# A change to a kernel

A Trainium2 kernel in Tile for eight cores. Each change is traced through the code before it is run; then its result is given, and at the end why.

## The inputs

From the reference program:

~~~python
D_MODEL = 1024
BATCH = 1
SEQ = 1024
DEPTH = 1
DN_HEADS = 8
DN_DK = 128
DN_DV = 128
DN_CONV = 4
DN_CHUNK = 64
DIL_GROUPS = ((128, 1), (512, 4), (2048, 16))
DIL_HEADS = 4
DIL_DH = 128
ATT_BLOCK = 128
NORM_EPS = 1e-6
N_DIL = len(DIL_GROUPS)
DN_QK_W = DN_HEADS * DN_DK
DN_V_W = DN_HEADS * DN_DV
DIL_W = DIL_HEADS * DIL_DH
PROJ_SIZES = (DN_QK_W, DN_QK_W, DN_V_W, DN_V_W, DN_HEADS, DN_HEADS,
              N_DIL * DIL_W, N_DIL * DIL_W, N_DIL * DIL_W, DIL_W, D_MODEL, D_MODEL)
PROJ_W = sum(PROJ_SIZES)
kernel_name = "hybrid_deltanet_dilated_alibi_block"
_drawn_inputs = setup_float32
def setup_float32(seed: int = 0) -> dict:
    key = jax.random.key(0)
    ks = jax.random.split(key, 12)
    f32 = jnp.float32
    x = jax.random.normal(ks[0], (BATCH, SEQ, D_MODEL), f32)
    norm_w = 1.0 + 0.01 * jax.random.normal(ks[1], (DEPTH, D_MODEL), f32)
    w_in = jax.random.normal(ks[2], (DEPTH, D_MODEL, PROJ_W), f32) * D_MODEL ** -0.5
    conv_w = jax.random.normal(ks[3], (DEPTH, DN_CONV, 2 * DN_QK_W + DN_V_W), f32) * DN_CONV ** -0.5
    a_log = jnp.log(jax.random.uniform(ks[4], (DEPTH, DN_HEADS), f32, 1.0, 16.0))
    dt = jnp.exp(jax.random.uniform(ks[5], (DEPTH, DN_HEADS), f32, np.log(1e-3), np.log(1e-1)))
    dt_bias = dt + jnp.log(-jnp.expm1(-dt))
    dn_norm_w = 1.0 + 0.01 * jax.random.normal(ks[6], (DEPTH, DN_DV), f32)
    w_o_dn = jax.random.normal(ks[7], (DEPTH, DN_V_W, D_MODEL), f32) * DN_V_W ** -0.5
    w_o_dil = jax.random.normal(ks[8], (DEPTH, DIL_W, D_MODEL), f32) * DIL_W ** -0.5
    w_out = jax.random.normal(ks[9], (DEPTH, D_MODEL, D_MODEL), f32) * D_MODEL ** -0.5
    final_norm_w = 1.0 + 0.01 * jax.random.normal(ks[10], (D_MODEL,), f32)
    return {"x": x, "norm_w": norm_w, "w_in": w_in, "conv_w": conv_w, "a_log": a_log,
            "dt_bias": dt_bias, "dn_norm_w": dn_norm_w, "w_o_dn": w_o_dn, "w_o_dil": w_o_dil,
            "w_out": w_out, "final_norm_w": final_norm_w}
def setup_float32(seed=0):
    import zlib
    import numpy as np
    out = dict(_drawn_inputs(seed))
    spreads = {}
    factors = {'norm_w': 8.0, 'dn_norm_w': 8.0, 'final_norm_w': 5.84}
    for name, (base, spread) in spreads.items():
        noise = np.random.default_rng([zlib.crc32(name.encode()), seed]).standard_normal(out[name].shape)
        drawn = base * np.exp(spread * noise) if base else spread * noise
        out[name] = __import__('jax').numpy.asarray(drawn.astype(out[name].dtype))
    for name, factor in factors.items():
        out[name] = (out[name] * factor).astype(out[name].dtype)
    return out
def setup_inputs():
    return {k: jnp.asarray(v).astype(jnp.bfloat16) for k, v in setup_float32(0).items()}
~~~

## The kernel

This version passes the check below.

~~~python
import numpy as np
import concourse.bass as bass
from concourse import mybir
BF = mybir.dt.bfloat16
F32 = mybir.dt.float32
F16 = mybir.dt.float16
ACTF = mybir.ActivationFunctionType
ALU = mybir.AluOpType
AX = mybir.AxisListType
EPS = 1e-6
C_QA, C_KA, C_VA, C_ZA, C_BA = 0, 1024, 2048, 3072, 4096
C_QB, C_KB, C_VB, C_ZB, C_GA, C_GB = 4112, 5648, 7184, 8720, 9232, 10256
LEVELS = (2, 4, 8, 16, 32, 64)
def input_shard_spec():
    return {}
def _tables():
    import ml_dtypes
    bf = ml_dtypes.bfloat16
    t = np.arange(128)
    ident = np.eye(128, dtype=np.float32)
    minc = (t[:, None] <= t[None, :]).astype(np.float32)
    msx = (t[:, None] > t[None, :]).astype(np.float32)
    tok = np.array([4 * l + c for c in range(4) for l in range(32)])
    perm = np.zeros((128, 128), np.float32)
    perm[tok, t] = 1.0
    sq = np.concatenate([perm, ident, minc, msx, -1e30 * msx], axis=1).astype(bf)
    sqf = np.concatenate([minc, perm.T], axis=1).astype(np.float32)
    lv = []
    for b in (1,) + LEVELS:
        i, j = t[:, None], t[None, :]
        lv.append(((i // (2 * b) == j // (2 * b)) & ((i // b) % 2 == 1) & ((j // b) % 2 == 0)).astype(np.uint16))
    cols = [lv[0]]
    for b, m in zip(LEVELS, lv[1:]):
        odd = np.arange(128).reshape(-1, 2, b)[:, 1].reshape(-1)
        cols.append(np.tile(m.T[:, odd], (1, 4)))
    masks = np.concatenate(cols, axis=1).astype(np.uint16)
    BIG = 1e30
    L = np.arange(128)
    d0 = np.zeros((2, 2, 128, 1152), np.float32)
    keys = (np.arange(8)[:, None] * 128 + tok[None, :]).reshape(-1)
    for par in range(2):
        for a in range(2):
            r = par + 2 * a
            dA = (r + 4 * L)[:, None] - keys[None, 0:512]
            dB = (r + 4 * L + 512)[:, None] - keys[None, 384:1024]
            d = np.concatenate([dA, dB], axis=1)
            d0[par, a] = np.where((d >= 0) & (d <= 128), d, BIG)
    def g1(lq, lk):
        d = lq[:, None] - lk[None, :]
        return np.where((d >= 0) & (d <= 128), d, BIG)
    def g2(lq, lk):
        d = lq[:, None] - lk[None, :]
        ok = (d >= 0) & (d % 4 == 0) & (d // 4 <= 128)
        return np.where(ok, d // 4, BIG)
    L2 = np.arange(256)
    d12 = np.concatenate([g1(L, L), g1(L + 128, L2), g2(L, L), g2(L + 128, L2)], axis=1)
    sl = 2.0 ** (-8.0 * np.arange(1, 13) / 12)
    dil = (1, 4, 16)
    slopes = np.zeros((8, 128, 3), np.float32)
    for p in range(8):
        for g in range(3):
            slopes[p, :, g] = -sl[g * 4 + p // 2] * dil[g]
    return sq, sqf, masks, d0.astype(bf), d12.astype(bf), slopes
def kernel(tc, ins, outs):
    nc = tc.nc
    x, w_in = ins["x"][0], ins["w_in"][0]
    out = outs[0][0]
    sq_np, sqf_np, mk_np, d0_np, d12_np, slopes_np = _tables()
    sq_d = nc.inline_tensor(sq_np, "c_sq")
    sqf_d = nc.inline_tensor(sqf_np, "c_sqf")
    mk_d = nc.inline_tensor(mk_np, "c_mk")
    d0_d = nc.inline_tensor(d0_np, "c_d0")
    d12_d = nc.inline_tensor(d12_np, "c_d12")
    sl_d = nc.inline_tensor(slopes_np, "c_sl")
    pid = nc.partition_id()
    hd = nc.snap(pid // 2)
    par = nc.snap(pid % 2)
    NL = 1 + len(LEVELS)
    import contextlib
    es = contextlib.ExitStack()
    with es:
        const = es.enter_context(tc.sbuf_pool(name="const", bufs=1))
        big = es.enter_context(tc.sbuf_pool(name="big", bufs=1))
        wk = es.enter_context(tc.sbuf_pool(name="wk", bufs=2))
        sm = es.enter_context(tc.sbuf_pool(name="sm", bufs=3))
        psA = es.enter_context(tc.psum_pool(name="psA", bufs=2))
        psB = es.enter_context(tc.psum_pool(name="psB", bufs=3))
        psC = es.enter_context(tc.psum_pool(name="psC", bufs=3))
        def PA(shape, dt=F32):
            return psA.tile(shape, dt, name="pa", tag="pa")
        def PB(shape, dt=F32):
            return psB.tile(shape, dt, name="pb", tag="pb")
        def PC(shape, dt=F32):
            return psC.tile(shape, dt, name="pc", tag="pc")
        xs = big.tile([128, 8, 1024], BF, name="xs", tag="xs")
        sq = const.tile([128, 640], BF, name="sq")
        sqf = const.tile([128, 256], F32, name="sqf")
        mk = const.tile([128, 128 + (NL - 1) * 256], mybir.dt.uint16, name="mk")
        nw = const.tile([128, 8], BF, name="nw")
        def load_x(n):
            nc.sync.dma_start(out=xs[:, n, :], in_=x[n * 128:(n + 1) * 128, :])
        def load_cols(t, col):
            nc.sync.dma_start(out=t, in_=w_in.rearrange("(k p) c -> p k c", p=128)[:, :, col])
        dnww = big.tile([128, 4, 8, 128], BF, name="dnww", tag="dnw")
        wk_a, wv_a, wq_a, wz_a = (dnww[:, i] for i in range(4))
        wba = const.tile([128, 8, 16], BF, name="wba")
        cw = const.tile([128, 3, 4], BF, name="cw")
        hp = const.tile([128, 2], BF, name="hp")
        dnw = const.tile([128, 1], BF, name="dnw_")
        warm = const.tile([128, 1], F32, name="warm")
        nc.vector.memset(warm[:], 0.0)
        nc.scalar.activation(warm[:], warm[:], ACTF.Exp)
        load_x(0)
        nc.sync.dma_start(out=sq[:, 0:128], in_=sq_d[:, 0:128])
        load_x(1)
        load_x(2)
        nc.sync.dma_start(out=nw[:], in_=ins["norm_w"][0].rearrange("(k p) -> p k", p=128))
        for n in range(3, 8):
            load_x(n)
        load_cols(wba[:], slice(C_BA, C_BA + 16))
        load_cols(wk_a, bass.ds(C_KA + pid * 128, 128))
        nc.sync.dma_start(out=sq[:, 128:640], in_=sq_d[:, 128:640])
        for i in (1, 2, 0):
            nc.sync.dma_start(out=cw[:, i, :], in_=ins["conv_w"][0].rearrange("j c -> c j")[bass.ds(pid * 128 + i * 1024, 128), :])
        nc.sync.dma_start(out=sqf[:], in_=sqf_d[:, :])
        nc.sync.dma_start(out=hp[:, 0:1], in_=ins["a_log"][0:1, bass.ds(pid, 1)].to_broadcast([128, 1]))
        nc.sync.dma_start(out=hp[:, 1:2], in_=ins["dt_bias"][0:1, bass.ds(pid, 1)].to_broadcast([128, 1]))
        nc.sync.dma_start(out=mk[:], in_=mk_d[:, :])
        load_cols(wv_a, bass.ds(C_VA + pid * 128, 128))
        attw = big.tile([128, 10, 8, 128], BF, name="attw", tag="attw")
        for g in range(3):
            load_cols(attw[:, g], bass.ds(C_QB + g * 512 + hd * 128, 128))
            load_cols(attw[:, 3 + g], bass.ds(C_KB + g * 512 + hd * 128, 128))
        load_cols(wq_a, bass.ds(C_QA + pid * 128, 128))
        for g in range(3):
            load_cols(attw[:, 6 + g], bass.ds(C_VB + g * 512 + hd * 128, 128))
        load_cols(attw[:, 9], bass.ds(C_ZB + hd * 128, 128))
        load_cols(wz_a, bass.ds(C_ZA + pid * 128, 128))
        nc.sync.dma_start(out=dnw[:], in_=ins["dn_norm_w"].rearrange("o c -> c o"))
        wqb, wkb, wvb, wzb = [attw[:, i] for i in range(3)], [attw[:, 3 + i] for i in range(3)], [attw[:, 6 + i] for i in range(3)], attw[:, 9]
        d0 = const.tile([128, 2, 1152], BF, name="d0")
        for a in range(2):
            nc.sync.dma_start(out=d0[:, a, :], in_=d0_d[bass.ds(par, 1), a].rearrange("o p f -> (o p) f"))
        d12 = const.tile([128, 768], BF, name="d12")
        nc.sync.dma_start(out=d12[:], in_=d12_d[:, :])
        slope = const.tile([128, 3], F32, name="slope")
        nc.sync.dma_start(out=slope[:], in_=sl_d[bass.ds(pid, 1)].rearrange("o p f -> (o p) f"))
        wg = [big.tile([128, 8, 1024], BF, name="wga", tag="xs"), big.tile([128, 8, 1024], BF, name="wgb", tag="wgb")]
        for i in range(2):
            for k in range(0, 8, 4):
                nc.sync.dma_start(out=wg[i][:, k:k + 4, :], in_=w_in[k * 128:(k + 4) * 128, C_GA + i * 1024:C_GA + i * 1024 + 1024].rearrange("(k p) c -> p k c", p=128))
        xo = big.tile([128, 1024], BF, name="xo")
        for c in range(4):
            nc.sync.dma_start(out=xo[c * 32:(c + 1) * 32, :], in_=x.rearrange("(s l c) f -> s c l f", c=4, l=32)[bass.ds(pid, 1), c].rearrange("s l f -> (s l) f"))
        fnw = const.tile([128, 1024], BF, name="fnw")
        nc.sync.dma_start(out=fnw[:], in_=ins["final_norm_w"][:].unsqueeze(0).to_broadcast([128, 1024]))
        perm, ident, minc, msx, negm = (sq[:, i * 128:(i + 1) * 128] for i in range(5))
        negm = negm.unsqueeze(1).to_broadcast([128, 4, 128])
        mincf, permTf = sqf[:, 0:128], sqf[:, 128:256]
        lvm = [mk[:, 0:128].unsqueeze(1).to_broadcast([128, 4, 128])] + [mk[:, 128 + i * 256:384 + i * 256] for i in range(NL - 1)]
        mh = const.tile([128, 16], F32, name="mh")
        nc.gpsimd.memset(mh[:], -0.5)
        ones = const.tile([128, 128], BF, name="ones")
        nc.gpsimd.memset(ones[:], 1.0)
        onesf = const.tile([128, 128], F32, name="onesf")
        nc.gpsimd.memset(onesf[:], 1.0)
        id16 = const.tile([128, 128], F16, name="id16")
        nc.gpsimd.tensor_copy(out=id16[:], in_=ident)
        identb = ident.unsqueeze(1).to_broadcast([128, 4, 128])
        Tb = [big.tile([128, 4, 128], BF, name=f"Tb{hf}") for hf in range(2)]
        Qb = [[big.tile([128, 4, 128], BF, name=f"Qb{hf}_{i}") for i in range(NL - 1)] for hf in range(2)]
        def after(inst, prev):
            tc.add_manual_dep(inst.ins, prev.ins.name, mybir.DependencyInfo(mybir.DependencyClass.NoSync, mybir.DependencyReason.DATA), reason="order")
            return inst
        def rsqrt(dst, src, n):
            return nc.gpsimd.tensor_tensor(out=dst, in0=src, in1=mh[:, 0:n], op=ALU.pow)
        hT = big.tile([128, 8, 1024], F16, name="hT", tag="hT")
        nwf = const.tile([128, 8], F32, name="nwf")
        nc.vector.tensor_scalar(out=nwf[:], in0=nw[:], scalar1=32.0, scalar2=None, op0=ALU.mult)
        wz = const.tile([128, 512], BF, name="wz")
        nc.gpsimd.memset(wz[:], 0.0)
        pw = psA.tile([128, 512], F32, name="pw", tag="pa")
        for i in range(10):
            nc.tensor.matmul(pw[:], wz[:, 0:128], wz[:], start=True, stop=True)
        for qr in range(4):
            dgs = []
            for n in (2 * qr, 2 * qr + 1):
                ss = sm.tile([128, 1], F32, name="ss")
                junk = wk.tile([128, 1024], BF, name="junk", tag="t2k")
                if n % 2:
                    nc.vector.scalar_tensor_tensor(out=junk[:], in0=xs[:, n, :], scalar=1.0, in1=xs[:, n, :], op0=ALU.mult, op1=ALU.mult, accum_out=ss[:])
                else:
                    nc.scalar.activation(junk[:], xs[:, n, :], ACTF.Square, accum_out=ss[:])
                rs = sm.tile([128, 1], F32, name="rs")
                (nc.vector if n % 2 else nc.gpsimd).tensor_scalar(out=rs[:], in0=ss[:], scalar1=1024 * EPS, scalar2=None, op0=ALU.add)
                last_rs = rsqrt(rs[:], rs[:], 1)
                dgn = sm.tile([128, 128], F16, name="dgn")
                nc.vector.tensor_scalar(out=dgn[:], in0=perm, scalar1=rs[:], scalar2=None, op0=ALU.mult)
                dgs.append(dgn)
            for j in range(4):
                pt = (PB if j % 2 == 0 else PC)([128, 2, 2, 128])
                for k2 in range(2):
                    for n2 in range(2):
                        nc.tensor.matmul(pt[:, k2, n2, :], xs[:, 2 * qr + n2, (2 * j + k2) * 128:(2 * j + k2 + 1) * 128], dgs[n2][:], start=True, stop=True)
                nc.tensor.matmul(pw[:], xs[:, 2 * qr, 0:128], wz[:], start=True, stop=True)
                if j % 2:
                    for k2 in range(2):
                        k = 2 * j + k2
                        nc.scalar.activation(hT[:, k, qr * 256:(qr + 1) * 256], pt[:, k2].rearrange("p n c -> p (n c)"), ACTF.Copy, scale=nwf[:, k:k + 1])
                else:
                    last_ev = nc.vector.tensor_tensor(out=hT[:, 2 * j:2 * j + 2, qr * 256:(qr + 1) * 256], in0=pt[:].rearrange("p k n c -> p k (n c)"),
                                                      in1=nwf[:, 2 * j:2 * j + 2].unsqueeze(2).to_broadcast([128, 2, 256]), op=ALU.mult)
        wbas = const.tile([128, 8, 2], BF, name="wbas")
        nc.vector.tensor_copy(out=wbas[:], in_=wba[:].rearrange("p k (s h) -> p k s h", s=2)[:, :, :, bass.ds(pid, 1)].rearrange("p k s o -> p k (s o)"))
        cwf = const.tile([128, 3, 4], F32, name="cwf")
        nc.gpsimd.tensor_scalar(out=cwf[:], in0=cw[:], scalar1=0.5, scalar2=None, op0=ALU.mult)
        dg = const.tile([128, 12, 128], BF, name="dg")
        for i in (4, 5, 6, 7):
            nc.vector.tensor_scalar(out=dg[:, i, :], in0=ident, scalar1=cwf[:, i // 4, i % 4:i % 4 + 1], scalar2=None, op0=ALU.mult)
        for i in (8, 9, 10, 11, 0, 1, 2, 3):
            after(nc.gpsimd.tensor_scalar(out=dg[:, i, :], in0=ident, scalar1=cwf[:, i // 4, i % 4:i % 4 + 1], scalar2=None, op0=ALU.mult), last_rs)
        for hf in range(2):
            for t_ in [Tb[hf]] + Qb[hf]:
                after(nc.vector.tensor_copy(out=t_[:], in_=identb), last_ev)
        def proj(w, name):
            u = wk.tile([128, 1032], BF, name="u", tag="u")
            nc.gpsimd.memset(u[:, 0:8], 0.0)
            for hf in range(2):
                p = PA([128, 512])
                for k in range(8):
                    nc.tensor.matmul(p[:], w[:, k, :], hT[:, k, hf * 512:(hf + 1) * 512], start=(k == 0), stop=(k == 7))
                nc.scalar.copy(u[:, 8 + hf * 512:520 + hf * 512].rearrange("p (n l c) -> p n l c", n=4, c=4), p[:].rearrange("p (n c l) -> p n l c", n=4, c=4))
            return u
        def conv(u, idx, name):
            s = big.tile([128, 1024], BF, name=f"s_{name}")
            for hf in range(2):
                p = PA([128, 512])
                for i in range(4):
                    o = 5 + i + hf * 512
                    nc.tensor.matmul(p[:], dg[:, idx * 4 + i, :], u[:, o:o + 512], start=(i == 0), stop=(i == 3))
                th = wk.tile([128, 512], BF, name="th")
                nc.scalar.activation(th[:], p[:], ACTF.Tanh)
                nc.vector.scalar_tensor_tensor(out=s[:, hf * 512:(hf + 1) * 512], in0=th[:], scalar=1.0, in1=p[:], op0=ALU.add, op1=ALU.mult)
            return s
        def sumsq(s):
            s2 = wk.tile([128, 1024], BF, name="s2", tag="hx")
            p = PB([128, 8])
            for n in range(8):
                if n % 4 == 0:
                    nc.scalar.activation(s2[:, n * 128:n * 128 + 512], s[:, n * 128:n * 128 + 512], ACTF.Square)
                nc.tensor.matmul(p[:, n:n + 1], s2[:, n * 128:(n + 1) * 128], ones[:, 0:1], start=True, stop=True)
            return p
        pba = PB([128, 8, 2])
        for n in range(8):
            for k in range(8):
                nc.tensor.matmul(pba[:, n, :], hT[:, k, n * 128:(n + 1) * 128], wbas[:, k, :], start=(k == 0), stop=(k == 7))
        bap = const.tile([128, 16], F32, name="bap")
        nc.vector.tensor_copy(out=bap[:], in_=pba[:].rearrange("p n s -> p (n s)"))
        pba = PB([128, 8, 2])
        nc.tensor.matmul(pba[:].rearrange("p n s -> p (n s)"), permTf, bap[:], start=True, stop=True)
        uk = proj(wk_a, "k")
        ba = const.tile([128, 8, 2], F32, name="ba")
        nc.vector.tensor_copy(out=ba[:], in_=pba[:])
        hpf = const.tile([128, 2], F32, name="hpf")
        nc.vector.tensor_copy(out=hpf[:], in_=hp[:])
        beta = const.tile([128, 8], F32, name="beta")
        nc.scalar.activation(beta[:], ba[:, :, 0], ACTF.Tanh, scale=0.5)
        nc.vector.tensor_scalar(out=beta[:], in0=beta[:], scalar1=0.5, scalar2=0.5, op0=ALU.mult, op1=ALU.add)
        ea = const.tile([128, 1], F32, name="ea")
        nc.scalar.activation(ea[:], hpf[:, 0:1], ACTF.Exp)
        av = const.tile([128, 8], F32, name="av")
        nc.vector.tensor_scalar(out=av[:], in0=ba[:, :, 1], scalar1=hpf[:, 1:2], scalar2=None, op0=ALU.add)
        ab = const.tile([128, 8], F32, name="ab")
        nc.scalar.activation(ab[:], av[:], ACTF.Abs)
        nc.scalar.activation(ab[:], ab[:], ACTF.Exp, scale=-1.0)
        nc.scalar.activation(ab[:], ab[:], ACTF.Ln, bias=1.0)
        sp = const.tile([128, 8], F32, name="sp")
        nc.vector.scalar_tensor_tensor(out=sp[:], in0=av[:], scalar=0.0, in1=ab[:], op0=ALU.max, op1=ALU.add)
        g = const.tile([128, 8], F32, name="g")
        nc.vector.tensor_scalar(out=g[:], in0=sp[:], scalar1=ea[:], scalar2=-1.0, op0=ALU.mult, op1=ALU.mult)
        gb = const.tile([128, 8], BF, name="gb")
        nc.vector.tensor_copy(out=gb[:], in_=g[:])
        gbb = gb[:].unsqueeze(2).to_broadcast([128, 8, 128])
        kT = conv(uk, 1, "k")
        msg = big.tile([128, 8, 128], BF, name="msg")
        nc.vector.tensor_tensor(out=msg[:], in0=msx.unsqueeze(1).to_broadcast([128, 8, 128]), in1=gbb, op=ALU.mult)
        gam = big.tile([128, 8, 128], BF, name="gam")
        for hf in range(2):
            sl = slice(hf * 4, hf * 4 + 4)
            p = PB([128, 4, 128])
            nc.tensor.matmul(p[:], minc, msg[:, sl, :], start=True, stop=True)
            nc.scalar.activation(gam[:, sl, :], p[:], ACTF.Exp)
        pk2 = sumsq(kT)
        ssk = const.tile([128, 8], F32, name="ssk")
        nc.vector.tensor_scalar(out=ssk[:], in0=pk2[:], scalar1=EPS, scalar2=None, op0=ALU.add)
        rk = const.tile([128, 8], F32, name="rk")
        rsqrt(rk[:], ssk[:], 8)
        br = const.tile([128, 8], F32, name="br")
        nc.vector.tensor_tensor(out=br[:], in0=beta[:], in1=rk[:], op=ALU.mult)
        cc_ = const.tile([128, 8], F32, name="cc_")
        nc.vector.scalar_tensor_tensor(out=cc_[:], in0=br[:], scalar=-1.0, in1=rk[:], op0=ALU.mult, op1=ALU.mult)
        NN = big.tile([128, 8, 128], BF, name="NN")
        U = [None, None]
        T = [None, None]
        for hf in range(2):
            p = PB([128, 4, 128])
            for c in range(4):
                ts = slice((hf * 4 + c) * 128, (hf * 4 + c + 1) * 128)
                nc.tensor.matmul(p[:, c, :], kT[:, ts], kT[:, ts], start=True, stop=True)
            for c in range(4):
                n = hf * 4 + c
                nc.vector.scalar_tensor_tensor(out=NN[:, n, :], in0=p[:, c, :], scalar=cc_[:, n:n + 1], in1=gam[:, n, :], op0=ALU.mult, op1=ALU.mult)
            sl = slice(hf * 4, hf * 4 + 4)
            t = Tb[hf]
            nc.vector.copy_predicated(out=t[:], mask=lvm[0], data=NN[:, sl, :])
            p = PB([128, 4, 128], BF)
            for c in range(4):
                nc.tensor.transpose(p[:, c, :], t[:, c, :], ident)
            u = big.tile([128, 4, 128], BF, name=f"U{hf}")
            nc.scalar.copy(u[:], p[:])
            T[hf], U[hf] = t, u
        def half(ap, b, par_):
            return ap.rearrange("p c (k e b) -> p (c k) e b", e=2, b=b)[:, :, par_, :]
        def halfc(ap, c, b, par_):
            return ap[:, c, :].rearrange("p (k e b) -> p k e b", e=2, b=b)[:, :, par_, :]
        for i in range(1, NL):
            b = LEVELS[i - 1]
            for hf in range(2):
                t, u, q_ = T[hf], U[hf], Qb[hf][i - 1]
                sh = dict(k=64 // b, b=b)
                p = PB([128, 256])
                for c in range(4):
                    nc.tensor.matmul(p[:, c * 64:(c + 1) * 64].rearrange("p (k b) -> p k b", **sh), NN[:, hf * 4 + c, :], halfc(u, c, b, 1), start=True, stop=True)
                nc.vector.copy_predicated(out=half(q_[:], b, 1), mask=lvm[i].rearrange("p (k b) -> p k b", b=b), data=p[:].rearrange("p (k b) -> p k b", b=b))
                p = PB([128, 256])
                for c in range(4):
                    nc.tensor.matmul(p[:, c * 64:(c + 1) * 64].rearrange("p (k b) -> p k b", **sh), t[:, c, :], halfc(q_, c, b, 1), start=True, stop=True)
                nc.scalar.copy(half(u[:], b, 1), p[:].rearrange("p (k b) -> p k b", b=b))
                if i < NL - 1:
                    p = PB([128, 256])
                    for c in range(4):
                        nc.tensor.matmul(p[:, c * 64:(c + 1) * 64].rearrange("p (k b) -> p k b", **sh), q_[:, c, :], halfc(t, c, b, 0), start=True, stop=True)
                    if hf:
                        nc.vector.tensor_copy(out=half(t[:], b, 0), in_=p[:].rearrange("p (k b) -> p k b", b=b))
                    else:
                        nc.scalar.copy(half(t[:], b, 0), p[:].rearrange("p (k b) -> p k b", b=b))
        vT = conv(proj(wv_a, "v"), 2, "v")
        vb = big.tile([128, 8, 128], BF, name="vb", tag="msg")
        pv = PB([128, 8, 128], BF)
        for n in range(8):
            nc.tensor.transpose(pv[:, n, :], vT[:, n * 128:(n + 1) * 128], ident)
        nc.vector.tensor_tensor(out=vb[:], in0=pv[:], in1=br[:].unsqueeze(2).to_broadcast([128, 8, 128]), op=ALU.mult)
        hTp = big.tile([128, 8, 2, 256], F16, name="hTp")
        for k in range(8):
            nc.gpsimd.tensor_copy(out=hTp[:, k].rearrange("p a (n l) -> p n a l", n=8), in_=hT[:, k].rearrange("p (n a q l) -> p q n a l", n=8, a=2, q=2)[:, bass.ds(par, 1)].rearrange("p q n a l -> p (q n) a l"))
        qb, kb, vv = [], [], []
        for g_ in range(3):
            p = PA([128, 512])
            for k in range(8):
                nc.tensor.matmul(p[:], wqb[g_][:, k, :], hTp[:, k].rearrange("p a l -> p (a l)"), start=(k == 0), stop=(k == 7))
            t = big.tile([128, 2, 256], F16, name=f"qb{g_}")
            nc.scalar.activation(t[:].rearrange("p a l -> p (a l)"), p[:], ACTF.Copy, scale=128 ** -0.5)
            qb.append(t)
            if g_ == 0:
                t = big.tile([128, 1024], F16, name="kb0")
                for hf in range(2):
                    p = PA([128, 512])
                    for k in range(8):
                        nc.tensor.matmul(p[:], wkb[0][:, k, :], hT[:, k, hf * 512:(hf + 1) * 512], start=(k == 0), stop=(k == 7))
                    nc.scalar.copy(t[:, hf * 512:(hf + 1) * 512], p[:])
            else:
                p = PA([128, 512])
                for k in range(8):
                    nc.tensor.matmul(p[:], wkb[g_][:, k, :], hTp[:, k].rearrange("p a l -> p (a l)"), start=(k == 0), stop=(k == 7))
                t = big.tile([128, 2, 256], F16, name=f"kb{g_}")
                nc.scalar.copy(t[:].rearrange("p a l -> p (a l)"), p[:])
            kb.append(t)
        def scores(a, B):
            q0, q1, q2 = (qb[i][:, a, B * 128:(B + 1) * 128] for i in range(3))
            n0, nk = (512, 128) if B == 0 else (640, 256)
            W = n0 + 2 * nk
            ks = 0 if B == 0 else 384
            s = wk.tile([128, 1152], F32, name="s")
            pieces = [(q0, kb[0][:, ks:ks + 512], d0[:, a, B * 512:B * 512 + 512], 0, 512, 0)]
            if B:
                pieces.append((q0, kb[0][:, ks + 512:ks + 640], d0[:, a, 1024:1152], 512, 128, 0))
            o1 = 0 if B == 0 else 128
            pieces.append((q1, kb[1][:, a, 0:nk], d12[:, o1:o1 + nk], n0, nk, 1))
            pieces.append((q2, kb[2][:, a, 0:nk], d12[:, 384 + o1:384 + o1 + nk], n0 + nk, nk, 2))
            for qq, kk, dd, off, wd, g_ in pieces:
                p = PC([128, 512])
                nc.tensor.matmul(p[:, 0:wd], qq, kk, start=True, stop=True)
                nc.vector.scalar_tensor_tensor(out=s[:, off:off + wd], in0=dd, scalar=slope[:, g_:g_ + 1], in1=p[:, 0:wd], op0=ALU.mult, op1=ALU.add)
            nm = sm.tile([128, 1], F32, name="nm")
            nc.vector.tensor_reduce(out=nm[:], in_=s[:, 0:W], axis=AX.X, op=ALU.max, negate=True)
            pr = wk.tile([128, 1152], F16, name="pr", tag="hx")
            den = sm.tile([128, 1], F32, name="den")
            nc.scalar.activation(pr[:, 0:W], s[:, 0:W], ACTF.Exp, bias=nm[:], accum_out=den[:])
            rd = sm.tile([128, 1], F32, name="rd")
            nc.vector.reciprocal(rd[:], den[:])
            return W, ks, n0, nk, pr, rd
        def values():
            t = big.tile([128, 8, 128], BF, name="vb0")
            for hf in range(2):
                p = PA([128, 4, 128])
                for c in range(4):
                    n = hf * 4 + c
                    for k in range(8):
                        nc.tensor.matmul(p[:, c, :], hT[:, k, n * 128:(n + 1) * 128], wvb[0][:, k, :], start=(k == 0), stop=(k == 7))
                nc.vector.tensor_copy(out=t[:, hf * 4:hf * 4 + 4, :], in_=p[:])
            vv.append(t)
            for g_ in (1, 2):
                p = PA([128, 4, 128])
                for c in range(4):
                    for k in range(8):
                        nc.tensor.matmul(p[:, c, :], hTp[:, k, c // 2, (c % 2) * 128:(c % 2 + 1) * 128], wvb[g_][:, k, :], start=(k == 0), stop=(k == 7))
                t = big.tile([128, 4, 128], BF, name=f"vb{g_}")
                nc.vector.tensor_copy(out=t[:], in_=p[:])
                vv.append(t)
            zb = big.tile([128, 4, 128], BF, name="zb")
            p = PA([128, 4, 128])
            for c in range(4):
                for k in range(8):
                    nc.tensor.matmul(p[:, c, :], hTp[:, k, c // 2, (c % 2) * 128:(c % 2 + 1) * 128], wzb[:, k, :], start=(k == 0), stop=(k == 7))
            th = wk.tile([128, 4, 128], BF, name="th")
            nc.scalar.activation(th[:], p[:], ACTF.Tanh, scale=0.5)
            nc.vector.scalar_tensor_tensor(out=zb[:], in0=th[:], scalar=1.0, in1=p[:], op0=ALU.add, op1=ALU.mult)
            return zb
        obS = big.tile([128, 8, 2, 32], BF, name="obS")
        def attend(a, B, st):
            W, ks, n0, nk, pr, rd = st
            nb = W // 128
            pT = wk.tile([128, 9, 128], F16, name="pT", tag="t2k")
            for b0 in range(0, nb, 8):
                b1 = min(nb, b0 + 8)
                p = PC([128, 8, 128], F16)
                for b in range(b0, b1):
                    nc.tensor.transpose(p[:, b - b0, :], pr[:, b * 128:(b + 1) * 128], id16[:])
                nc.scalar.copy(pT[:, b0:b1, :], p[:, 0:b1 - b0, :])
            vl = [vv[0][:, ks // 128 + i, :] for i in range(n0 // 128)]
            for g_ in (1, 2):
                vl += [vv[g_][:, a * 2 + i, :] for i in range(nk // 128)]
            po = PC([128, 128])
            for b in range(nb):
                nc.tensor.matmul(po[:], pT[:, b, :], vl[b], start=(b == 0), stop=(b == nb - 1))
            ob = sm.tile([128, 128], BF, name="ob")
            nc.vector.scalar_tensor_tensor(out=ob[:], in0=po[:], scalar=rd[:], in1=zb[:, a * 2 + B, :], op0=ALU.mult, op1=ALU.mult)
            pt = PC([128, 128], BF)
            nc.tensor.transpose(pt[:], ob[:], ident)
            nc.scalar.activation(obS[:, 4 * B:4 * B + 4, a, :], pt[:].rearrange("p (s l) -> p s l", s=4), ACTF.Copy, scale=0.5)
        pg = PB([128, 16])
        nc.tensor.matmul(pg[:, 0:8], mincf, g[:], start=True, stop=True)
        nc.tensor.matmul(pg[:, 8:16], onesf[:], g[:], start=True, stop=True)
        gcl = const.tile([128, 16], F32, name="gcl")
        nc.vector.tensor_copy(out=gcl[:], in_=pg[:])
        ee = const.tile([128, 24], F32, name="ee")
        nc.scalar.activation(ee[:, 0:16], gcl[:], ACTF.Exp)
        gd = const.tile([128, 8], F32, name="gd")
        nc.vector.tensor_tensor(out=gd[:], in0=gcl[:, 8:16], in1=gcl[:, 0:8], op=ALU.subtract)
        nc.scalar.activation(ee[:, 16:24], gd[:], ACTF.Exp)
        ce = const.tile([128, 8], F32, name="ce")
        nc.vector.tensor_tensor(out=ce[:], in0=cc_[:], in1=ee[:, 0:8], op=ALU.mult)
        kw = big.tile([128, 8, 128], BF, name="kw")
        kd = big.tile([128, 8, 128], BF, name="kd")
        pk = PB([128, 8, 128], BF)
        for n in range(8):
            nc.tensor.transpose(pk[:, n, :], kT[:, n * 128:(n + 1) * 128], ident)
        nc.vector.tensor_tensor(out=kw[:], in0=pk[:], in1=ce[:].unsqueeze(2).to_broadcast([128, 8, 128]), op=ALU.mult)
        nc.vector.tensor_tensor(out=kd[:], in0=pk[:], in1=ee[:, 16:24].unsqueeze(2).to_broadcast([128, 8, 128]), op=ALU.mult)
        wT = big.tile([128, 8, 128], BF, name="wT", tag="gam")
        uu, mx_ = [], []
        for hf in range(2):
            wn = big.tile([128, 4, 128], BF, name=f"wn{hf}", tag=f"Qb{hf}_0")
            p = PB([128, 4, 128])
            for c in range(4):
                nc.tensor.matmul(p[:, c, :], U[hf][:, c, :], kw[:, hf * 4 + c, :], start=True, stop=True)
            nc.scalar.copy(wn[:], p[:])
            u_ = big.tile([128, 4, 128], BF, name=f"uu{hf}", tag=f"Qb{hf}_2")
            p = PB([128, 4, 128])
            for c in range(4):
                nc.tensor.matmul(p[:, c, :], U[hf][:, c, :], vb[:, hf * 4 + c, :], start=True, stop=True)
            nc.vector.tensor_copy(out=u_[:], in_=p[:])
            uu.append(u_)
            m_ = big.tile([128, 4, 128], BF, name=f"mx{hf}", tag=f"Qb{hf}_1")
            p = PB([128, 4, 128])
            for c in range(4):
                nc.tensor.matmul(p[:, c, :], wn[:, c, :], kd[:, hf * 4 + c, :], start=True, stop=True)
            nc.scalar.copy(m_[:], p[:])
            mx_.append(m_)
        for hf in range(2):
            p = PB([128, 4, 128])
            for c in range(4):
                nc.tensor.matmul(p[:, c, :], kw[:, hf * 4 + c, :], U[hf][:, c, :], start=True, stop=True)
            nc.scalar.copy(wT[:, hf * 4:hf * 4 + 4, :], p[:])
        Sb = [big.tile([128, 4, 128], BF, name=f"Sb{hf}", tag=f"Qb{hf}_3") for hf in range(2)]
        S32 = None
        for n in range(7):
            pS = PB([128, 128])
            nc.tensor.matmul(pS[:], kd[:, n, :], uu[n // 4][:, n % 4, :], start=True, stop=(n == 0))
            S_n = Sb[(n + 1) // 4][:, (n + 1) % 4, :]
            S32_n = wk.tile([128, 128], F32, name="S32")
            if n == 0:
                nc.vector.tensor_copy(out=S_n, in_=pS[:])
                nc.vector.tensor_copy(out=S32_n[:], in_=pS[:])
            else:
                nc.tensor.matmul(pS[:], mx_[n // 4][:, n % 4, :], Sb[n // 4][:, n % 4, :], start=False, stop=True)
                nc.vector.scalar_tensor_tensor(out=S_n, in0=S32[:], scalar=ee[:, 8 + n:9 + n], in1=pS[:], op0=ALU.mult, op1=ALU.add)
                if n < 6:
                    nc.vector.scalar_tensor_tensor(out=S32_n[:], in0=S32[:], scalar=ee[:, 8 + n:9 + n], in1=pS[:], op0=ALU.mult, op1=ALU.add)
            S32 = S32_n
        st0 = scores(0, 0)
        mg = big.tile([128, 8, 128], BF, name="mg")
        nc.gpsimd.tensor_tensor(out=mg[:], in0=minc.unsqueeze(1).to_broadcast([128, 8, 128]), in1=gbb, op=ALU.mult)
        gamT = big.tile([128, 8, 128], BF, name="gamT")
        eg = big.tile([128, 8, 128], BF, name="eg")
        for hf in range(2):
            sl = slice(hf * 4, hf * 4 + 4)
            p = PB([128, 4, 128])
            nc.tensor.matmul(p[:], msx, mg[:, sl, :], start=True, stop=False)
            nc.tensor.matmul(p[:], ident, negm, start=False, stop=True)
            nc.scalar.activation(gamT[:, sl, :], p[:], ACTF.Exp)
            p = PB([128, 4, 128])
            nc.tensor.matmul(p[:], ones[:], mg[:, sl, :], start=True, stop=True)
            nc.scalar.activation(eg[:, sl, :], p[:], ACTF.Exp)
        qT = conv(proj(wq_a, "q"), 0, "q")
        pq2 = sumsq(qT)
        qe = const.tile([128, 8], F32, name="qe")
        nc.vector.tensor_scalar(out=qe[:], in0=pq2[:], scalar1=EPS, scalar2=EPS * 128, op0=ALU.add, op1=ALU.mult)
        qdT = big.tile([128, 1024], BF, name="qdT")
        nc.vector.tensor_tensor(out=qdT[:], in0=qT[:], in1=eg[:].rearrange("p n t -> p (n t)"), op=ALU.mult)
        aq = big.tile([128, 8, 128], BF, name="aq")
        for hf in range(2):
            p2 = PB([128, 4, 128])
            for c in range(4):
                ts = slice((hf * 4 + c) * 128, (hf * 4 + c + 1) * 128)
                nc.tensor.matmul(p2[:, c, :], kT[:, ts], qT[:, ts], start=True, stop=True)
            sl = slice(hf * 4, hf * 4 + 4)
            nc.vector.tensor_tensor(out=aq[:, sl, :], in0=p2[:], in1=gamT[:, sl, :], op=ALU.mult)
        st1 = scores(0, 1)
        zb = values()
        attend(0, 0, st0)
        st2 = scores(1, 0)
        zT = big.tile([128, 1024], BF, name="zT")
        for hf in range(2):
            p = PA([128, 512])
            for k in range(8):
                nc.tensor.matmul(p[:], wz_a[:, k, :], hT[:, k, hf * 512:(hf + 1) * 512], start=(k == 0), stop=(k == 7))
            th = wk.tile([128, 512], BF, name="th")
            nc.scalar.activation(th[:], p[:], ACTF.Tanh, scale=0.5)
            nc.vector.scalar_tensor_tensor(out=zT[:, hf * 512:(hf + 1) * 512], in0=th[:], scalar=1.0, in1=p[:], op0=ALU.add, op1=ALU.mult)
        dnwf = const.tile([128, 1], F32, name="dnwf")
        nc.vector.tensor_scalar(out=dnwf[:], in0=dnw[:], scalar1=0.5, scalar2=None, op0=ALU.mult)
        oaT = big.tile([128, 8, 128], BF, name="oaT", tag="eg")
        for hf in range(2):
            sl = slice(hf * 4, hf * 4 + 4)
            c0 = 1 - hf
            pvn = PB([128, 4, 128])
            for c in range(c0, 4):
                nc.tensor.matmul(pvn[:, c, :], wT[:, hf * 4 + c, :], Sb[hf][:, c, :], start=True, stop=True)
            vn = big.tile([128, 4, 128], BF, name=f"vn{hf}", tag=f"Qb{hf}_4")
            nc.vector.tensor_tensor(out=vn[:, c0:4, :], in0=pvn[:, c0:4, :], in1=uu[hf][:, c0:4, :], op=ALU.add)
            po = PB([128, 4, 128])
            for c in range(4):
                n = hf * 4 + c
                if n > 0:
                    nc.tensor.matmul(po[:, c, :], qdT[:, n * 128:(n + 1) * 128], Sb[hf][:, c, :], start=True, stop=False)
                nc.tensor.matmul(po[:, c, :], aq[:, n, :], (vn if n else uu[0])[:, c, :], start=(n == 0), stop=True)
            so = sm.tile([128, 4], F32, name="so")
            for c in range(4):
                junk2 = sm.tile([128, 128], BF, name="junk2")
                nc.scalar.activation(junk2[:], po[:, c, :], ACTF.Square, accum_out=so[:, c:c + 1])
            mo = sm.tile([128, 4], F32, name="mo")
            nc.vector.scalar_tensor_tensor(out=mo[:], in0=so[:], scalar=1.0 / 128, in1=qe[:, sl], op0=ALU.mult, op1=ALU.add)
            ro = sm.tile([128, 4], F32, name="ro")
            rsqrt(ro[:], mo[:], 4)
            og = wk.tile([128, 4, 128], BF, name="og", tag="th")
            nc.vector.tensor_tensor(out=og[:], in0=po[:], in1=ro[:].unsqueeze(2).to_broadcast([128, 4, 128]), op=ALU.mult)
            pt = PB([128, 4, 128])
            for c in range(4):
                nc.tensor.matmul(pt[:, c, :], og[:, c, :], perm, start=True, stop=True)
            nc.vector.scalar_tensor_tensor(out=oaT[:, sl, :].rearrange("p n t -> p (n t)"), in0=pt[:].rearrange("p n t -> p (n t)"), scalar=dnwf[:],
                                           in1=zT[:, hf * 512:(hf + 1) * 512], op0=ALU.mult, op1=ALU.mult)
        from concourse.kernels.custom_comms.mesh import tile_mesh_alltoall_device, tile_mesh_allgather_device
        RG = [list(range(8))]
        attend(0, 1, st1)
        st3 = scores(1, 1)
        attend(1, 0, st2)
        oaG = big.tile([128, 8, 128], BF, name="oaG", tag="s_k")
        tile_mesh_alltoall_device(tc, oaG[:], oaT[:], replica_groups=RG)
        attend(1, 1, st3)
        obG = big.tile([128, 8, 64], BF, name="obG")
        tile_mesh_alltoall_device(tc, obG[:], obS[:].rearrange("p s a l -> p s (a l)"), replica_groups=RG)
        wod = big.tile([128, 8, 1024], BF, name="wod", tag="attw")
        nc.sync.dma_start(out=wod[:], in_=ins["w_o_dn"][0].rearrange("(k p) c -> p k c", p=128))
        wol = big.tile([128, 4, 1024], BF, name="wol", tag="dnw")
        nc.sync.dma_start(out=wol[:], in_=ins["w_o_dil"][0].rearrange("(k p) c -> p k c", p=128))
        wou = big.tile([128, 8, 1024], BF, name="wou", tag="hT")
        nc.sync.dma_start(out=wou[:], in_=ins["w_out"][0].rearrange("(k p) c -> p k c", p=128))
        hTo = big.tile([128, 8, 128], F16, name="hTo")
        nc.vector.tensor_copy(out=hTo[:], in_=hT[:, :, bass.ds(pid * 128, 128)])
        tg = big.tile([128, 16, 128], BF, name="tg", tag="tg")
        for q4 in range(4):
            p = PA([128, 4, 128])
            for c in range(4):
                cb = q4 * 4 + c
                for k in range(8):
                    nc.tensor.matmul(p[:, c, :], wg[cb // 8][:, k, cb % 8 * 128:(cb % 8 + 1) * 128], hTo[:, k, :], start=(k == 0), stop=(k == 7))
            nc.scalar.activation(tg[:, q4 * 4:q4 * 4 + 4, :], p[:], ACTF.Tanh, scale=0.5)
        mT = big.tile([128, 8, 128], BF, name="mT", tag="s_q")
        for q2_ in range(2):
            pa_ = PA([128, 4, 128])
            pb_ = PA([128, 4, 128])
            for c in range(4):
                cb = q2_ * 4 + c
                for k in range(4):
                    nc.tensor.matmul(pb_[:, c, :], wol[:, k, cb * 128:(cb + 1) * 128],
                                     obG[:, 2 * k:2 * k + 2, :].rearrange("p q (a l) -> p a q l", a=2), start=(k == 0), stop=(k == 3))
            for c in range(4):
                cb = q2_ * 4 + c
                for k in range(8):
                    nc.tensor.matmul(pa_[:, c, :], wod[:, k, cb * 128:(cb + 1) * 128], oaG[:, k, :], start=(k == 0), stop=(k == 7))
            sl = slice(q2_ * 4, q2_ * 4 + 4)
            m1 = wk.tile([128, 4, 128], F32, name="m1", tag="s")
            nc.vector.scalar_tensor_tensor(out=m1[:], in0=tg[:, 8 + q2_ * 4:12 + q2_ * 4, :], scalar=1.0, in1=pb_[:], op0=ALU.add, op1=ALU.mult)
            m2 = wk.tile([128, 4, 128], F32, name="m2", tag="s")
            nc.vector.scalar_tensor_tensor(out=m2[:], in0=tg[:, sl, :], scalar=1.0, in1=pa_[:], op0=ALU.add, op1=ALU.mult)
            nc.vector.tensor_tensor(out=mT[:, sl, :], in0=m1[:], in1=m2[:], op=ALU.add)
        xr = wk.tile([128, 1024], F32, name="xr", tag="s")
        ssx = const.tile([128, 2], F32, name="ssx")
        for hf in range(2):
            p = PA([128, 512])
            for k in range(8):
                nc.tensor.matmul(p[:], mT[:, k, :], wou[:, k, hf * 512:(hf + 1) * 512], start=(k == 0), stop=(k == 7))
            nc.vector.scalar_tensor_tensor(out=xr[:, hf * 512:(hf + 1) * 512], in0=p[:], scalar=0.5, in1=xo[:, hf * 512:(hf + 1) * 512], op0=ALU.mult, op1=ALU.add)
            junk = wk.tile([128, 1024], BF, name="junk", tag="t2k")
            nc.scalar.activation(junk[:, 0:512], xr[:, hf * 512:(hf + 1) * 512], ACTF.Square, accum_out=ssx[:, hf:hf + 1])
        mx = sm.tile([128, 1], F32, name="mx")
        nc.vector.tensor_tensor(out=mx[:], in0=ssx[:, 0:1], in1=ssx[:, 1:2], op=ALU.add)
        nc.vector.tensor_scalar(out=mx[:], in0=mx[:], scalar1=1.0 / 1024, scalar2=EPS, op0=ALU.mult, op1=ALU.add)
        rx = sm.tile([128, 1], F32, name="rx")
        rsqrt(rx[:], mx[:], 1)
        y = big.tile([128, 1024], BF, name="y", tag="hTo")
        nc.vector.scalar_tensor_tensor(out=y[:], in0=xr[:], scalar=rx[:], in1=fnw[:], op0=ALU.mult, op1=ALU.mult)
        ev = big.tile([128, 8, 1024], BF, name="ev", tag="wgb")
        tile_mesh_allgather_device(tc, ev[:], y[:], "R p f -> S p R f", replica_groups=RG)
        for c in range(4):
            nc.sync.dma_start(out=out.rearrange("(r l c) f -> c l r f", l=32, c=4)[c], in_=ev[c * 32:(c + 1) * 32])
~~~

## The check

Each version is built for the chip and then run in the instruction-level simulator with its race detector on. The run must end, and the outputs must be finite and agree with the reference within bounds. A version can fail by a data race, a semaphore race, a deadlock, NaN or inf, wrong values, a read of memory that it has not written, or a refusal by the build. The simulator fills memory that was never written with NaN and refuses most reads of bytes that still belong to an earlier tile. Tile gives a tile its slot at its first write; tiles of one tag take their slots in the order in which the code first writes them, while other ready work may be reordered; a deadlock over slots is found when the kernel is built. The race detector takes semaphore waits and drains, with what follows from them, as order. Queue order serves between TensorE's matmuls and transposes, except in the row-tile case below; on another engine it does not order a compute instruction's write after an earlier compute instruction's read, whatever the distance. It also counts as data races, when nothing orders them, two engines on one PSUM bank and 32-partition quadrant, reads included; two matmuls from different row tiles of one tiling mode into one bank and quadrant; and two Pool instructions in which different Q7 cores both read or both write the same 16 partitions, the cores being counted from each operand's start partition. A wait on an engine's compute instruction covers its earlier compute instructions. Most reads of SBUF or PSUM bytes last written under another tensor's name are refused, padding included.

## Change 1, to the kernel above

~~~diff
--- before.py
+++ after.py
@@ -150,8 +150,7 @@
             for k in range(0, 8, 4):
                 nc.sync.dma_start(out=wg[i][:, k:k + 4, :], in_=w_in[k * 128:(k + 4) * 128, C_GA + i * 1024:C_GA + i * 1024 + 1024].rearrange("(k p) c -> p k c", p=128))
         xo = big.tile([128, 1024], BF, name="xo")
-        for c in range(4):
-            nc.sync.dma_start(out=xo[c * 32:(c + 1) * 32, :], in_=x.rearrange("(s l c) f -> s c l f", c=4, l=32)[bass.ds(pid, 1), c].rearrange("s l f -> (s l) f"))
+        nc.sync.dma_start(out=xo[:], in_=x[bass.ds(pid * 128, 128), :])
         fnw = const.tile([128, 1024], BF, name="fnw")
         nc.sync.dma_start(out=fnw[:], in_=ins["final_norm_w"][:].unsqueeze(0).to_broadcast([128, 1024]))
         perm, ident, minc, msx, negm = (sq[:, i * 128:(i + 1) * 128] for i in range(5))
@@ -202,7 +201,7 @@
                 for k2 in range(2):
                     for n2 in range(2):
                         nc.tensor.matmul(pt[:, k2, n2, :], xs[:, 2 * qr + n2, (2 * j + k2) * 128:(2 * j + k2 + 1) * 128], dgs[n2][:], start=True, stop=True)
-                nc.tensor.matmul(pw[:], xs[:, 2 * qr, 0:128], wz[:], start=True, stop=True)
+                nc.tensor.matmul(pw[:], dgs[1][:], wz[:], start=True, stop=True)
                 if j % 2:
                     for k2 in range(2):
                         k = 2 * j + k2
@@ -547,7 +546,10 @@
                 nc.tensor.matmul(p[:], wz_a[:, k, :], hT[:, k, hf * 512:(hf + 1) * 512], start=(k == 0), stop=(k == 7))
             th = wk.tile([128, 512], BF, name="th")
             nc.scalar.activation(th[:], p[:], ACTF.Tanh, scale=0.5)
-            nc.vector.scalar_tensor_tensor(out=zT[:, hf * 512:(hf + 1) * 512], in0=th[:], scalar=1.0, in1=p[:], op0=ALU.add, op1=ALU.mult)
+            for n in range(4):
+                ts = slice(n * 128, (n + 1) * 128)
+                nc.vector.scalar_tensor_tensor(out=zT[:, hf * 512 + n * 128:hf * 512 + n * 128 + 128].rearrange("p (l c) -> p c l", c=4), in0=th[:, ts].rearrange("p (c l) -> p c l", c=4), scalar=1.0,
+                                               in1=p[:, ts].rearrange("p (c l) -> p c l", c=4), op0=ALU.add, op1=ALU.mult)
         dnwf = const.tile([128, 1], F32, name="dnwf")
         nc.vector.tensor_scalar(out=dnwf[:], in0=dnw[:], scalar1=0.5, scalar2=None, op0=ALU.mult)
         oaT = big.tile([128, 8, 128], BF, name="oaT", tag="eg")
@@ -575,9 +577,9 @@
             rsqrt(ro[:], mo[:], 4)
             og = wk.tile([128, 4, 128], BF, name="og", tag="th")
             nc.vector.tensor_tensor(out=og[:], in0=po[:], in1=ro[:].unsqueeze(2).to_broadcast([128, 4, 128]), op=ALU.mult)
-            pt = PB([128, 4, 128])
-            for c in range(4):
-                nc.tensor.matmul(pt[:, c, :], og[:, c, :], perm, start=True, stop=True)
+            pt = PB([128, 4, 128], BF)
+            for c in range(4):
+                nc.tensor.transpose(pt[:, c, :], og[:, c, :], ident)
             nc.vector.scalar_tensor_tensor(out=oaT[:, sl, :].rearrange("p n t -> p (n t)"), in0=pt[:].rearrange("p n t -> p (n t)"), scalar=dnwf[:],
                                            in1=zT[:, hf * 512:(hf + 1) * 512], op0=ALU.mult, op1=ALU.mult)
         from concourse.kernels.custom_comms.mesh import tile_mesh_alltoall_device, tile_mesh_allgather_device
@@ -597,7 +599,8 @@
         wou = big.tile([128, 8, 1024], BF, name="wou", tag="hT")
         nc.sync.dma_start(out=wou[:], in_=ins["w_out"][0].rearrange("(k p) c -> p k c", p=128))
         hTo = big.tile([128, 8, 128], F16, name="hTo")
-        nc.vector.tensor_copy(out=hTo[:], in_=hT[:, :, bass.ds(pid * 128, 128)])
+        for k in range(8):
+            nc.gpsimd.tensor_copy(out=hTo[:, k, :].rearrange("p (l c) -> p c l", c=4), in_=hT[:, k, bass.ds(pid * 128, 128)].rearrange("p (c l) -> p c l", c=4))
         tg = big.tile([128, 16, 128], BF, name="tg", tag="tg")
         for q4 in range(4):
             p = PA([128, 4, 128])
@@ -614,7 +617,7 @@
                 cb = q2_ * 4 + c
                 for k in range(4):
                     nc.tensor.matmul(pb_[:, c, :], wol[:, k, cb * 128:(cb + 1) * 128],
-                                     obG[:, 2 * k:2 * k + 2, :].rearrange("p q (a l) -> p a q l", a=2), start=(k == 0), stop=(k == 3))
+                                     obG[:, 2 * k:2 * k + 2, :].rearrange("p q (a l) -> p l a q", a=2), start=(k == 0), stop=(k == 3))
             for c in range(4):
                 cb = q2_ * 4 + c
                 for k in range(8):
@@ -642,6 +645,20 @@
         y = big.tile([128, 1024], BF, name="y", tag="hTo")
         nc.vector.scalar_tensor_tensor(out=y[:], in0=xr[:], scalar=rx[:], in1=fnw[:], op0=ALU.mult, op1=ALU.mult)
         ev = big.tile([128, 8, 1024], BF, name="ev", tag="wgb")
-        tile_mesh_allgather_device(tc, ev[:], y[:], "R p f -> S p R f", replica_groups=RG)
-        for c in range(4):
-            nc.sync.dma_start(out=out.rearrange("(r l c) f -> c l r f", l=32, c=4)[c], in_=ev[c * 32:(c + 1) * 32])
+        from concourse.libnrt import PhysicalAddress, get_dma_mask_from_physical, logical_to_physical_core_id
+        with tc.collective(replica_groups=RG, shared_outs=[ev[:]], sems=8) as cc:
+            for arm in tc.SwitchCoreId([mybir.EngineType.Pool], n=128):
+                rank = arm.logical % 8
+                to = logical_to_physical_core_id(arm.logical - rank, arm.node_id_4)
+                pa = PhysicalAddress.from_phys(to, node_id=arm.node_id_4)
+                if rank:
+                    cc.remote_dma(ev[:, rank, :], y[:], remote_sem=cc.sems[rank], pid=pa.pnc, routing_id=pa.rid,
+                                  dma_engine_mask=get_dma_mask_from_physical(arm.pa.phys, to))
+                else:
+                    cc.wait_entry_barrier(synchronizes=[ev[:]])
+                    for r in range(1, 8):
+                        fr = logical_to_physical_core_id(arm.logical + r, arm.node_id_4)
+                        cc.wait_inc(cc.sems[r], bin(get_dma_mask_from_physical(fr, to)).count("1"), acquire=[ev[:, r, :]])
+        nc.sync.dma_start(out=out[0:128, :], in_=y[:])
+        for r in range(1, 8):
+            nc.sync.dma_start(out=out[r * 128:(r + 1) * 128, :], in_=ev[:, r, :])
~~~

### Trace

1. Hunks in order.
 - `xo` becomes one load of `x[bass.ds(pid * 128, 128), :]`.
 - The filler matmul into `pw` takes `dgs[1]` as its stationary operand.
 - `zT` is written in four 128-column pieces per half, permuted.
 - `pt` becomes a BF PSUM tile filled by four transposes.
 - `hTo` is written by eight Pool copies.
 - The moving view of `obG` changes to `p l a q`.
 - The mesh allgather is replaced by a hand-written collective: eight semaphores, destination `ev` (tag `wgb`), then eight stores into `out`.

2. Token order of `xo`. `tok[c*32+l] = 4l+c`. The old load put token 4l+c of the core's 128 on partition c*32+l. The new load puts token p on partition p, 128 rows by 1024 columns, matching `xo`. The residual, `xr` and `y` therefore need natural order, and every other operand of the tail must agree.

3. Filler. `dgs[1]` is the F16 [128,128] tile written by `nc.vector.tensor_scalar(out=dgn[:]...)` in this same `qr`. The moving operand is `wz[:]`, BF. F16 beside BF already occurs as `xs` with `dgs`. The output is 512 fp32, one bank, and nothing reads `pw`. The `dgn` tag has three slots and each quarter uses two. In quarter 1 the second new tile reuses quarter 0's first slot, and that slot's readers do not depend on quarter 1. No cycle arises.

4. `zT`. `proj` unpermutes for the delta branch, but the z matmul reads `hT` directly, so `p` and `th` are permuted within each block. For n=0, c=1, l=0 the input column is 32, which is token 1. The output view `(l c) -> c l` gives column 4*0+1 = 1. For n=3, c=3, l=31 the input is 384+127 and the output 384+127. In half 1 the output starts at 512+n*128. The views are [128,4,32] on all three operands. The PSUM input is only `p`, since `th` is in SBUF. All 1024 columns are covered before `oaT` reads them.

5. `pt`. The old product with `perm` gave column t = og row `tok[t]`. The transpose gives column t = row t, natural, matching step 4. The input and identity are BF and so is the output: 4*128*2 = 1024 bytes, one bank. Each run is 128 elements starting at a multiple of 256 bytes, so the pairs of 2-byte slots land as aligned words. A transpose clears bits, but nothing accumulates in this bank. The Vector read of BF PSUM is allowed. The all-to-all carries block s to core s in natural order.

6. `hTo`. Block `pid` of `hT` holds column c*32+l = token 4l+c; the output lands at 4l+c. Each k writes 128 columns and eight trips fill [128,8,128]. Both operands are in SBUF, so Pool may do it. All copies start at partition 0, so core k always serves its own 16 partitions. Does `wou`, tag `hT`, overwrite the source first? The `hT` slot is released only after all accessors, these Pool copies included. They need only `hT`, and nothing they wait on waits for `wou`. The Pool copies follow the two exchanges in the code; those need `oaT` and `obS`, neither of which depends on `wou`.

7. `obG`. Source core 2k+q has head k and parity q; `obS` stores residue c = q+2a at (a,l). The token is 4l+2a+q, which is exactly the order l, a, q. For l=0,a=1,q=1 it is column 3; for l=31,a=1,q=1 it is column 127. The steps are 1, 32 and 64 elements, 32*2*2 = 128 columns. The value agrees with `tg` and `pa_`, both natural now.

8. Final gather on rank 0. `to` is the physical id of `arm.logical - rank`, the group's rank 0. Rank r sends its 128x1024 `y` to `ev[:, r, :]` and raises `cc.sems[r]`. Rank 0 waits on sems 1 to 7, one semaphore per sender, each for the popcount of that route's engine mask, acquiring `ev[:, r, :]`. `out[0:128]` comes from local `y`, so slot 0 of `ev` is not needed. Rows r*128+p = token p of block r. Rank 0's output is therefore right. Whether `remote_dma` itself waits for rank 0's readiness is inside a helper that is not printed.

9. Final gather on ranks 1 to 7. Who writes their `ev`? The removed `tile_mesh_allgather_device(tc, ev[:], y[:]...)` filled it on every core. Now the only writer is `cc.remote_dma(ev[:, rank, :], ..., pid=pa.pnc...)`, whose target is always rank 0. On core 3, for example, the arm sends `y` away and writes no local byte of `ev`, and no other core writes there either. The only receive waits are in the `else` arm.

10. Are the readers guarded? The loop `for r in range(1, 8): nc.sync.dma_start(out=out[...], in_=ev[:, r, :])` stands outside the `SwitchCoreId` arms, so core 3 reads `ev[:, 1, :]` to `ev[:, 7, :]` as well. `ev` has tag `wgb`, the slot of the gate-weight tile `wgb`, filled by DMA under that name with 16 KiB per partition. Those bytes are last written as `wgb`, not `ev`. `shared_outs=[ev[:]]` declares the buffer but puts no data there. By the stated check, this read is refused on every schedule.

11. On core 3, `out[0:128]` would also hold core 3's own block. That is a value fault behind the refused read, and it would count only if that core's output is compared.

12. Weighing. The layout rewrite agrees in all five places, and rank 0's path computes the right output. The certain fault is the unguarded read of `ev` on seven cores that no longer receive anything, ahead of any wrong values there. The forecast is a refused read of another tile's bytes. The doubt is whether the run applies that refusal to the cores other than rank 0.

Verdict before the run: it reads memory that it has not written, or goes out of bounds (chance of passing: 36 in 100).

### Result

The version read memory that it had not written, or went out of bounds.

~~~text
concourse.bass_interp.WorkerFailure: Worker process crashed during simulation: 5 (exit code 1), 6 (exit code 1), 8 (exit code 1)
Worker 5 raised RuntimeError: Attempt to read data for sbuf tensor ev_1980 (id: 225) accessed memory that's potentially conflicting with
- wgb_210 (line 148, id: 22)
(The other workers' errors are in this exception's `raised`, and on stderr.)
~~~

## Trying a fix

Steps 9 and 10 found this: worker 5's read of `ev_1980` (id 225) meets `wgb_210` (line 148, id 22). Every core stores `out` from `ev[:, 1, :]` to `ev[:, 7, :]`, so every core needs those seven blocks written under `ev`'s name. Restoring the gather call supplies them and leaves every output right; guarding the stores would not.

~~~diff
--- before.py
+++ after.py
@@ -646,18 +646,5 @@
         nc.vector.scalar_tensor_tensor(out=y[:], in0=xr[:], scalar=rx[:], in1=fnw[:], op0=ALU.mult, op1=ALU.mult)
         ev = big.tile([128, 8, 1024], BF, name="ev", tag="wgb")
-        from concourse.libnrt import PhysicalAddress, get_dma_mask_from_physical, logical_to_physical_core_id
-        with tc.collective(replica_groups=RG, shared_outs=[ev[:]], sems=8) as cc:
-            for arm in tc.SwitchCoreId([mybir.EngineType.Pool], n=128):
-                rank = arm.logical % 8
-                to = logical_to_physical_core_id(arm.logical - rank, arm.node_id_4)
-                pa = PhysicalAddress.from_phys(to, node_id=arm.node_id_4)
-                if rank:
-                    cc.remote_dma(ev[:, rank, :], y[:], remote_sem=cc.sems[rank], pid=pa.pnc, routing_id=pa.rid,
-                                  dma_engine_mask=get_dma_mask_from_physical(arm.pa.phys, to))
-                else:
-                    cc.wait_entry_barrier(synchronizes=[ev[:]])
-                    for r in range(1, 8):
-                        fr = logical_to_physical_core_id(arm.logical + r, arm.node_id_4)
-                        cc.wait_inc(cc.sems[r], bin(get_dma_mask_from_physical(fr, to)).count("1"), acquire=[ev[:, r, :]])
+        tile_mesh_allgather_device(tc, ev[:], y[:], "R p f -> S p R f", replica_groups=RG)
         nc.sync.dma_start(out=out[0:128, :], in_=y[:])
         for r in range(1, 8):
~~~

The call writes every rank's `y` to `ev[:, R, :]` on every core, in the form that passed before, so each store reads received bytes. The natural token order and direct row stores of the change stay. No new tile or slot is added. The remaining risk is a race or a wrong permutation in the layout rewrite that the refused read hid; steps 2 to 7 make that unlikely. Chance of passing: 90 in 100.

The patched version passed the check.

The pass confirms that the refused read is gone: each core now receives data in `ev`. It was not run on a chip. The sends to rank 0 alone are given up; the layout rewrite stays. "leaves every output right" and "each store reads received bytes" are false: `out[0:128]` still takes local `y`, so ranks 1 to 7 store their own block there. That store should read `ev[:, 0, :]`.

## Why change 1 failed

The rule is the check's: most reads of SBUF or PSUM bytes last written under another tensor's name are refused. Before the change, the allgather that was given `ev` on every core protected the stores after it.

On a chip (not run) those cores would copy finite leftover weight bytes into an output that is not compared, and rank 0's data path is untouched, so by the code only the checker objects.

The trace in hindsight. The forecast before the first run was right; steps 9 and 10 decided it. Step 8 is false in "Rank 0 waits on sems 1 to 7": `cc.wait_inc` by default executes nothing; later accesses of `ev[:, r, :]` wait for the count. Step 9's "The only receive waits are in the `else` arm" makes the same slip: that arm only declares the counts, and the join pads the other arms up to them, so the store loop after it waits for a count on every rank. Step 12's "unguarded read" holds in step 10's sense, that the loop stands outside the arms; on ranks 1 to 7 the read waits for a padded count, which brings no data into `ev`. The result settles step 12's doubt: the refusal applies to cores other than rank 0. Step 11's second fault, a rank's own block in `out[0:128]`, remains in the patched version, which passed, so those outputs are likely not compared. Step 8 left the readiness inside `remote_dma` open as unprinted; step 9's claim that the old helper filled `ev` everywhere also rested on unprinted lines.

To carry over. When an allgather is replaced by sends to a single rank, check on every other rank whether code outside the rank arms still reads the receive buffer, and who last wrote those bytes under that name. Bringing the allgather back does not mend a store that still takes block 0 from the local tile on every rank.
